# A change to a kernel

A Trainium2 kernel in Tile. Each change is traced through the code before it is run; then its result is given, and at the end why.

## The inputs

From the reference program:

~~~python
D_MODEL = 1024
BATCH = 1
SEQ = 1024
DEPTH = 1
DEC_BATCH = 1
DEC_SEQ = 64
PAST_LEN = 512
CHUNK = 64
N_META = 16
HEAD_DIM = 64
D_ATT = D_MODEL // 2
D_CONV = D_MODEL - D_ATT
N_HEADS = D_ATT // HEAD_DIM
N_KV = 2
GROUP = N_HEADS // N_KV
KV_DIM = N_KV * HEAD_DIM
WINDOW = 128
BAND_CHUNKS = -(-WINDOW // CHUNK) + 1
CONV_W = 31
RMS_EPS = 1e-6
LN_EPS = 1e-5
ATTN_SCALE = HEAD_DIM ** -0.5
SPLIT_IDX = [D_ATT, D_ATT + KV_DIM, D_ATT + 2 * KV_DIM, 2 * D_ATT + 2 * KV_DIM,
             2 * D_ATT + 2 * KV_DIM + 2 * D_CONV]
D_IN = 2 * D_ATT + 2 * KV_DIM + 3 * D_CONV
kernel_name = "hymba_swa_sink_conformer_conv_stream_step"
_drawn_inputs = setup_inputs
def setup_inputs(seed: int = 0) -> dict:
    key = jax.random.key(seed)
    ks = jax.random.split(key, 18)
    rows = min(WINDOW, PAST_LEN)
    f32 = jnp.float32
    nrm = lambda k, shp: jax.random.normal(k, shp, f32)
    return {
        "x_prompt": nrm(ks[0], (BATCH, SEQ, D_MODEL)),
        "x_sample": nrm(ks[1], (DEC_BATCH, DEC_SEQ, D_MODEL)),
        "cache_k": nrm(ks[2], (DEPTH, DEC_BATCH, rows, N_KV, HEAD_DIM)),
        "cache_v": nrm(ks[3], (DEPTH, DEC_BATCH, rows, N_KV, HEAD_DIM)),
        "state_conv": 0.5 * nrm(ks[4], (DEPTH, DEC_BATCH, CONV_W - 1, D_CONV)),
        "meta_tokens": nrm(ks[5], (N_META, D_MODEL)),
        "g_pre": 1.0 + 0.05 * nrm(ks[6], (DEPTH, D_MODEL)),
        "w_in": nrm(ks[7], (DEPTH, D_MODEL, D_IN)) * D_MODEL ** -0.5,
        "sinks": 0.5 * nrm(ks[8], (DEPTH, N_HEADS)),
        "g_att": 1.0 + 0.05 * nrm(ks[9], (DEPTH, D_ATT)),
        "conv_w": nrm(ks[10], (DEPTH, CONV_W, D_CONV)) * CONV_W ** -0.5,
        "ln_g": 1.0 + 0.05 * nrm(ks[11], (DEPTH, D_CONV)),
        "ln_b": 0.02 * nrm(ks[12], (DEPTH, D_CONV)),
        "w_pw": nrm(ks[13], (DEPTH, D_CONV, D_CONV)) * D_CONV ** -0.5,
        "g_conv": 1.0 + 0.05 * nrm(ks[14], (DEPTH, D_CONV)),
        "w_out": nrm(ks[15], (DEPTH, D_ATT + D_CONV, D_MODEL)) * (D_ATT + D_CONV) ** -0.5,
        "g_post": 1.0 + 0.05 * nrm(ks[16], (DEPTH, D_MODEL)),
    }
def setup_inputs(seed=0):
    import zlib
    import numpy as np
    out = dict(_drawn_inputs(seed))
    spreads = {}
    factors = {'sinks': 8.0, 'ln_b': 5.586}
    for name, (base, spread) in spreads.items():
        noise = np.random.default_rng([zlib.crc32(name.encode()), seed]).standard_normal(out[name].shape)
        drawn = base * np.exp(spread * noise) if base else spread * noise
        out[name] = __import__('jax').numpy.asarray(drawn.astype(out[name].dtype))
    for name, factor in factors.items():
        out[name] = (out[name] * factor).astype(out[name].dtype)
    return out
~~~

## The kernel

This version passes the check below.

~~~python
from contextlib import ExitStack, contextmanager
import numpy as np
import concourse.bass as bass
import concourse.tile as tile
from concourse import mybir
from concourse.masks import make_identity
from concourse._compat import with_exitstack
F32 = mybir.dt.float32
F32R = mybir.dt.float32r
AF = mybir.ActivationFunctionType
ALU = mybir.AluOpType
P = 128
D = 1024
SEQ = 1024
DEC = 64
META = 16
NTOK = SEQ + DEC + META
NQ = SEQ + DEC
KT = D // P
HD = 64
NH = 8
W = 31
LEFT = W - 1
UW = LEFT + SEQ + LEFT + DEC
HW = UW - LEFT
SOFF = SEQ + LEFT
CH = ((0, 384), (384, 768), (768, NTOK))
LNC = ((0, 280), (280, 560), (560, 840), (840, HW))
LNR = ((0, 384), (384, 768), (768, HW))
NCHUNK = SEQ // HD
NKEY = 192 + META + 1
RMS_EPS = 1e-6
LN_EPS = 1e-5
QT, AT, BT, GAT, GBT = 0, 4, 8, 12, 16
KM, VM = 20, 21
PW = 22
WORDER = [AT, BT, AT + 1, BT + 1, KM, AT + 2, BT + 2, VM, AT + 3, BT + 3] + [
    QT, QT + 1, QT + 2, QT + 3, GBT, GBT + 1, GBT + 2, GAT, GBT + 3, GAT + 1, GAT + 2, GAT + 3, PW, PW + 1]
@with_exitstack
def layer_kernel(ctx: ExitStack, tc: tile.TileContext, x, x_fm, w_in, w_pw, w_out, vec, g_post,
                 bias_in, cache_kT, cache_k, cache_v, stateT,
                 y_p, y_s, nk_p, nv_p, nc_p, nk_s, nv_s, nc_s):
    nc = tc.nc
    @contextmanager
    def prio(p):
        old = tc.cur_priority
        tc.cur_priority = p
        yield
        tc.cur_priority = old
    keep = tc.keep_in_program_order
    pinned = [True]
    class Engine:
        def __init__(self, engine):
            self.engine = engine
        def __getattr__(self, name):
            op = getattr(self.engine, name)
            def call(*a, **k):
                ins = op(*a, **k)
                return keep(ins) if pinned[0] else ins
            return call
    act, dve, pool = Engine(nc.scalar), Engine(nc.vector), Engine(nc.gpsimd)
    def mm(*a, **k):
        return tc.keep_in_program_order(nc.tensor.matmul(*a, **k))
    def tp(*a, **k):
        return tc.keep_in_program_order(nc.tensor.transpose(*a, **k))
    const = ctx.enter_context(tc.tile_pool(name="const", bufs=1))
    bigp = ctx.enter_context(tc.tile_pool(name="bigp", bufs=1))
    wp = ctx.enter_context(tc.tile_pool(name="wp", bufs=2))
    m4 = ctx.enter_context(tc.tile_pool(name="m4", bufs=2))
    sm = ctx.enter_context(tc.tile_pool(name="sm", bufs=2))
    psum = ctx.enter_context(tc.tile_pool(name="psum", bufs=1, space=bass.MemoryType.PSUM))
    def ps_tile(tag, bufs, name):
        return psum.tile([P, 512], F32, tag=tag, bufs=bufs, name=name)
    def chunks(ap):
        return ap.rearrange("p (c q) -> p c q", q=HD)
    def mm_ps(name):
        return ps_tile("mm", 3, name)
    def qtile(name, shape, dt=F32):
        return sm.tile(list(shape), dt, tag="qb", bufs=1, name=name)
    def slot(tag, name, shape=(P, 1152), dt=F32):
        return m4.tile(list(shape), dt, tag=tag, bufs=4 if tag == "B" else 2, name=name)
    URG = -100000
    ident = const.tile([P, P], F32, name="ident")
    make_identity(nc, ident)
    ones_m = const.tile([P, P], F32, name="ones_m")
    dve.memset(ones_m, 1.0 / 512.0)
    mhalf = const.tile([P, 1], F32, name="mhalf")
    dve.memset(mhalf, -0.5)
    zero = const.tile([P, 1], F32, name="zero")
    dve.memset(zero, 0.0)
    warm = const.tile([P, 1], F32, name="warm")
    act.activation(warm, mhalf, AF.Sigmoid)
    vt = const.tile([P, 28 + 4 * W], F32, name="vec_t")
    bias = const.tile([P, 4, NKEY], F32, name="bias")
    kwh = [[const.tile([P, NKEY + 1], F32R, name=f"kwh{i}_{g}") for g in range(2)] for i in range(2)]
    kwl = [const.tile([P, NKEY + 1], F32R, name=f"kwl{i}") for i in range(2)]
    vB = [const.tile([P, P], F32, name=f"vB{i}") for i in range(2)]
    kTb = sm.tile([P, NTOK], F32, tag="kT", bufs=1, name="kTb")
    vTb = sm.tile([P, NTOK], F32, tag="vT", bufs=1, name="vTb")
    H = const.tile([P, 4, HW], F32, name="H")
    sqc = const.tile([P, HW], F32, name="sqc")
    ra = const.tile([P, 9], F32, name="ra")
    rc = const.tile([P, 9], F32, name="rc")
    g_pre = vt[:, 0:8]
    g_ac = vt[:, 8:16]
    ln_g = vt[:, 16:20]
    ln_b = vt[:, 20:24]
    snk = vt[:, 24:28]
    def conv_w(i, j):
        return vt[:, 28 + i * W + j:29 + i * W + j]
    raws = {}
    halves = {}
    pre = {}
    def load_raw(p, parts=((0, KT),)):
        if p < len(WORDER) and (p not in raws or parts[0][0]):
            m = WORDER[p]
            src = w_in[m] if m < PW else w_pw[m - PW]
            if not parts[0][0]:
                raws[p] = wp.tile([P, KT, P], F32, tag="wraw", bufs=2, name=f"wraw{m}") if p != 2 else None
            for a, b in parts:
                if p == 2:
                    halves[a] = sm.tile([P, 4, P], F32, tag="asq", bufs=2, name=f"wraw{m}_{a}")
                    nc.sync.dma_start(halves[a], src[:, a * P:b * P].rearrange("p (k c) -> p k c", c=P))
                    continue
                nc.sync.dma_start(raws[p][:, a:b], src[:, a * P:b * P].rearrange("p (k c) -> p k c", c=P))
    def split_w(p, on_dve=False, dst=None, a=0, b=KT):
        m = WORDER[p]
        load_raw(p)
        if not a:
            pre[m] = dst or (wp.tile([P, KT, P], F32R, tag="whi", name=f"whi{m}"),
                             wp.tile([P, KT, P], F32R, tag="wlo", name=f"wlo{m}"))
        hi, lo = pre[m]
        raw, hi, lo = halves[a] if p == 2 else raws[p][:, a:b], hi[:, a:b], lo[:, a:b]
        if on_dve:
            dve.tensor_copy(hi, raw)
        else:
            act.activation(hi, raw, AF.Copy)
        pool.tensor_tensor(out=lo, in0=raw, in1=hi.bitcast(F32), op=ALU.subtract)
    def ahead(mi, n):
        p = WORDER.index(mi)
        if n == 0:
            load_raw(p + 2)
        if n == (0 if AT <= mi < BT else 2 if BT <= mi < GAT else 1):
            split_w(p + 1)
    KG = ((0, 3), (3, 6), (6, KT))
    xT = []
    xg = {}
    rbc = {}
    hoff = ((0, 0), (1344, 1344), (0, 384))
    rx = {}
    diag = {}
    Hflat = H.rearrange("p a b -> p (a b)")
    def width(n):
        return CH[n][1] - CH[n][0]
    def load_x(n, g):
        w = width(n)
        a, b = KG[g]
        if g == 0:
            xT.append(bigp.tile([P, KT, 2, w], F32R, tag=f"big{n}", name=f"xT{n}"))
        t = slot(("T", "P", "B")[g], f"x{n}_{g}") if n < 2 else (kTb, vTb, sqc)[g]
        xg[n, g] = t[:, :(b - a) * w].rearrange("p (k t) -> p k t", t=w)
        o = KT * CH[n][0]
        keep(nc.sync.dma_start(xg[n, g], x_fm[:, o + a * w:o + b * w].rearrange("p (k t) -> p k t", t=w)))
    def split_x(n, k):
        hi_x(n, k)
        lo_x(n, k)
    def hi_x(n, k):
        src = xg[n, k // 3][:, k % 3]
        hi = xT[n][:, k, 0, :]
        act.activation(hi, src, AF.Copy, scale=g_pre[:, k:k + 1])
    def lo_x(n, k):
        src = xg[n, k // 3][:, k % 3]
        hi, lo = xT[n][:, k, 0, :], xT[n][:, k, 1, :]
        dve.scalar_tensor_tensor(out=lo, in0=src, scalar=g_pre[:, k:k + 1], in1=hi.bitcast(F32),
                                 op0=ALU.mult, op1=ALU.subtract)
    def rstd_of(dst, ss, r, n):
        dve.tensor_scalar(out=ss[:r, 0:1], in0=ss[:r, 0:1], scalar1=1.0 / n, scalar2=RMS_EPS,
                                op0=ALU.mult, op1=ALU.add)
        pool.tensor_tensor(out=dst[:r], in0=ss[:r, 0:1], in1=mhalf[:r], op=ALU.pow)
    def sq_of(n, k):
        w = width(n)
        o = hoff[n][k // 4] + k * w
        return Hflat[:, o:o + w]
    def square_x(n, g):
        w = width(n)
        a, b = KG[g]
        for k0, k1 in ((a, b),) if n < 2 or g != 1 else ((a, a + 1), (a + 1, b)):
            o = hoff[n][k0 // 4]
            act.activation(Hflat[:, o + k0 * w:o + k1 * w],
                           xg[n, g][:, k0 - a:k1 - a].rearrange("p k t -> p (k t)"), AF.Square)
    def pair_x():
        pool.tensor_tensor(out=sq_of(0, 6), in0=sq_of(0, 6), in1=sq_of(0, 7), op=ALU.add)
    def sum_x(n):
        w = width(n)
        for h in (4, 2, 1):
            o = hoff[n][h // 4] + h * w
            pool.tensor_tensor(out=Hflat[:, :h * w], in0=Hflat[:, :h * w], in1=Hflat[:, o:o + h * w], op=ALU.add)
    def renorm(g):
        a, b = KG[g]
        xf = xg[0, g]
        for k in range(a, b):
            act.activation(xf[:, k - a], xf[:, k - a], AF.Copy, scale=g_pre[:, k:k + 1])
        pool.tensor_tensor(out=xf, in0=xf, in1=rbc[0].unsqueeze(1).broadcast_to([P, b - a, 384]), op=ALU.mult)
    def resplit(g):
        a, b = KG[g]
        xf = xg[0, g]
        hi, lo = xT[0][:, a:b, 0, :], xT[0][:, a:b, 1, :]
        act.activation(hi, xf, AF.Copy)
        pool.tensor_tensor(out=lo, in0=xf, in1=hi.bitcast(F32), op=ALU.subtract)
    def add_x(n, g):
        a, b = KG[g]
        if n == 0:
            b = min(b, 7)
        for k in range(max(a, 1), b):
            dve.tensor_tensor(out=sq_of(n, 0), in0=sq_of(n, 0), in1=sq_of(n, k), op=ALU.add)
    def x_tiles(n):
        w = width(n)
        return [(j, o, min(P, w - o)) for j, o in enumerate(range(0, w, P))]
    def stat_x(n):
        ps = ps_tile("pt", 2, f"xs{n}")
        r = rx[n] = sm.tile([P, 4], F32, tag="rln", bufs=2, name=f"rx{n}")
        dve.memset(r, 1.0)
        for j, o, w in x_tiles(n):
            mm(ps[:w, 2 * j:2 * j + 2], lhsT=sq_of(n, 0)[:, o:o + w], rhs=ones_m[:, 0:2], start=True, stop=True)
        for j, o, w in x_tiles(n):
            dve.tensor_scalar(out=r[:w, j:j + 1], in0=ps[:w, 2 * j:2 * j + 1], scalar1=512.0 / D,
                              scalar2=RMS_EPS, op0=ALU.mult, op1=ALU.add)
        pool.tensor_tensor(out=r[:, :3], in0=r[:, :3], in1=mhalf.broadcast_to([P, 3]), op=ALU.pow)
    def diag_x(n):
        r = rx[n]
        diag[n] = sm.tile([P, 384], F32, tag="gate", bufs=7, name=f"xd{n}")
        for j, o, w in x_tiles(n):
            dve.tensor_scalar(out=diag[n][:, o:o + w], in0=ident[:, :w], scalar1=r[:, j:j + 1],
                              scalar2=512.0, op0=ALU.mult, op1=ALU.mult)
    def bcast_x(n):
        w = width(n)
        ps = ps_tile("pt", 2, f"xr{n}")
        mm(ps[:, :w], lhsT=ones_m, rhs=diag[n][:, :w], start=True, stop=True)
        rbc[n] = ps[:, :w]
        if n == 0:
            rbc[n] = sm.tile([P, 384], F32, tag="gate", bufs=7, name="rbc")
            act.activation(rbc[n], ps[:, :w], AF.Copy)
    def scale_x(n, g):
        a, b = KG[g]
        dve.tensor_tensor(out=xg[n, g], in0=xg[n, g],
                          in1=rbc[n].unsqueeze(1).broadcast_to([P, b - a, width(n)]), op=ALU.mult)
    KS = [(k, s) for k in range(KT) for s in range(3)]
    SK = [(k, s) for k in range(KT) for s in range(2)] + [(k, 2) for k in range(KT)]
    HK = [(k, s) for k in range(KT) for s in (0, 2, 1)]
    def unit(mi, n, done, seq=None, ps=None):
        c0, c1 = CH[n]
        if mi not in (KM, VM) and not (AT <= mi < GAT):
            c1 = min(c1, NQ)
        wd = c1 - c0
        box = []
        first = seq is not None
        seq = seq or (KS if n else SK)
        def step(k, s):
            def go():
                if not box:
                    box.append(ps_tile(ps, 2, f"g{mi}_{n}") if ps else mm_ps(f"g{mi}_{n}"))
                    if not first:
                        ahead(mi, n)
                hi, lo = pre[mi]
                lw, part = ((hi, 0), (hi, 1), (lo, 0))[s]
                mm(box[0][:, :wd], lhsT=lw[:, k, :], rhs=xT[n][:, k, part, :wd],
                   start=((k, s) == seq[0]), stop=((k, s) == seq[-1]))
                if (k, s) == seq[-1]:
                    with prio(URG):
                        done(box[0], n, c0, c1)
            return go
        return [step(k, s) for k, s in seq]
    queue = []
    taps = []
    pace = [8.6, 0]
    def tick():
        if taps:
            pace[1] += 1
            if pace[1] >= pace[0]:
                pace[1] -= pace[0]
                f, j = taps.pop(0)
                f(j)
    def fill(k):
        for _ in range(min(k, len(queue))):
            queue.pop(0)()
            tick()
    def drain():
        fill(len(queue))
    def ucols(c0, c1):
        out = []
        for a, b, off in ((0, SEQ, LEFT), (SEQ, NQ, 2 * LEFT), (NQ, NTOK, LEFT - NTOK)):
            s, e = max(c0, a), min(c1, b)
            if s < e:
                out.append((s, e, s + off))
        return out
    us = {}
    late = []
    def ab_units(i, seqs=(None,) * 3, ps=None):
        out = []
        pas = {}
        def start():
            us[i] = u = slot("B", f"u{i}")
            dve.memset(u[:, 0:LEFT - META], 0.0)
            nc.sync.dma_start(u[:, LEFT + SEQ:LEFT + SEQ + LEFT], stateT[:, i, :])
        def done_a(ps, n, c0, c1):
            if n == 0:
                start()
            pas[n] = ps
        def done_b(pb, n, c0, c1):
            if n or i > 1:
                sg = new_sg(n)
                act.activation(sg[:, :c1 - c0], pb[:, :c1 - c0], AF.Sigmoid)
                glu(sg, n, c0, c1)
                return
            box = []
            def first():
                sg = new_sg(n)
                box.append(sg)
                dve.tensor_tensor(out=sg, in0=pb[:, :384], in1=rbc[0], op=ALU.mult)
                act.activation(sg, sg, AF.Sigmoid)
            def second():
                dve.tensor_tensor(out=box[0], in0=box[0], in1=rbc[0], op=ALU.mult)
                glu(box[0], n, c0, c1)
            late.extend((first, second))
        def new_sg(n):
            return sm.tile([P, 384], F32, tag="gate", bufs=7, name=f"sg{i}_{n}")
        def glu(sg, n, c0, c1):
            u = us[i]
            for s, e, o in ucols(c0, c1):
                dve.tensor_tensor(out=u[:, o:o + e - s], in0=pas[n][:, s - c0:e - c0],
                                        in1=sg[:, s - c0:e - c0], op=ALU.mult)
            if n == 2:
                conv(i)
        for n in range(3):
            out.append((unit(AT + i, n, done_a, seqs[n], None if n else ps),
                        unit(BT + i, n, done_b, seqs[n], None if n else ps)))
        return out
    def conv_outs(i):
        u = us[i]
        ps = ps_tile("pt", 2, f"uo{i}")
        tp(ps[:LEFT, 0:P], u[:, SEQ:SEQ + LEFT], ident)
        tp(ps[:LEFT, P:2 * P], u[:, UW - LEFT:UW], ident)
        so = sm.tile([P, 2 * P], F32, tag="gate", bufs=7, name=f"uso{i}")
        act.activation(so[:LEFT], ps[:LEFT, :2 * P], AF.Copy)
        nc.sync.dma_start(nc_p[:, i * P:(i + 1) * P], so[:LEFT, 0:P])
        nc.sync.dma_start(nc_s[:, i * P:(i + 1) * P], so[:LEFT, P:2 * P])
    def conv(i):
        u = us[i]
        h = H[:, i, :]
        def tap(j):
            if j == 0:
                keep(dve.tensor_scalar(out=h, in0=u[:, 0:HW], scalar1=conv_w(i, 0), scalar2=None,
                                             op0=ALU.mult))
            else:
                keep(dve.scalar_tensor_tensor(out=h, in0=u[:, j:j + HW], scalar=conv_w(i, j), in1=h,
                                                    op0=ALU.mult, op1=ALU.add))
        taps.extend([(tap, j) for j in range(W)])
    def gtile(name):
        return sm.tile([P, 384], F32, tag="gate", bufs=7, name=name)
    rln = {}
    def ln_pre(n):
        a, b = LNR[n]
        hc = H[:, :, a:b]
        t = sqc[:, a:b]
        dve.tensor_tensor(out=t, in0=hc[:, 0], in1=hc[:, 1], op=ALU.add)
        dve.tensor_tensor(out=t, in0=t, in1=hc[:, 2], op=ALU.add)
        dve.tensor_tensor(out=t, in0=t, in1=hc[:, 3], op=ALU.add)
    def ln_mean(n):
        a, b = LNR[n]
        w = b - a
        hc = H[:, :, a:b]
        mu = mm_ps(f"mu{n}")
        mm(mu[:, :w], lhsT=ones_m, rhs=sqc[:, a:b], start=True, stop=True)
        dve.tensor_tensor(out=hc, in0=hc, in1=mu[:, :w].unsqueeze(1).broadcast_to([P, 4, w]),
                                op=ALU.subtract)
        v = sqc[:, a:b]
        act.activation(v, hc[:, 0], AF.Square)
        for i in range(1, 4):
            q = gtile(f"vq{n}_{i}")[:, :w]
            act.activation(q, hc[:, i], AF.Square)
            pool.tensor_tensor(out=v, in0=v, in1=q, op=ALU.add)
    def ln_tiles(n):
        a, b = LNR[n]
        return [(j, o, min(P, b - a - o)) for j, o in enumerate(range(0, b - a, P))]
    def ln_var(n):
        a, b = LNR[n]
        ps = mm_ps(f"var{n}")
        r = rln[n] = sm.tile([P, 4], F32, tag="rln", bufs=2, name=f"rln{n}")
        dve.memset(r, 1.0)
        for j, o, w in ln_tiles(n):
            mm(ps[:w, 2 * j:2 * j + 2], lhsT=sqc[:, a + o:a + o + w], rhs=ones_m[:, 0:2], start=True, stop=True)
        for j, o, w in ln_tiles(n):
            dve.tensor_scalar(out=r[:w, j:j + 1], in0=ps[:w, 2 * j:2 * j + 1], scalar1=LN_EPS,
                                    scalar2=None, op0=ALU.add)
        nt = len(ln_tiles(n))
        pool.tensor_tensor(out=r[:, :nt], in0=r[:, :nt], in1=mhalf.broadcast_to([P, nt]), op=ALU.pow)
    def ln_diag(n):
        a, b = LNR[n]
        d = sqc[:, a:b]
        for j, o, wt in ln_tiles(n):
            dve.tensor_scalar(out=d[:, o:o + wt], in0=ident[:, :wt], scalar1=rln[n][:, j:j + 1],
                                    scalar2=512.0, op0=ALU.mult, op1=ALU.mult)
    def ln_scale(n):
        a, b = LNR[n]
        w = b - a
        hc = H[:, :, a:b]
        ps = mm_ps(f"rstd{n}")
        mm(ps[:, :w], lhsT=ones_m, rhs=sqc[:, a:b], start=True, stop=True)
        dve.tensor_tensor(out=hc, in0=hc, in1=ps[:, :w].unsqueeze(1).broadcast_to([P, 4, w]),
                                op=ALU.mult)
    def ln_silu(n):
        a, b = LNC[n]
        w = b - a
        hc = H[:, :, a:b]
        for i in range(4):
            keep(act.activation(H[:, i, a:b], H[:, i, a:b], AF.Silu, scale=ln_g[:, i:i + 1],
                                      bias=ln_b[:, i:i + 1]))
        zh = slot("T", f"zh{n}", (P, 4, 280), F32R)
        zl = slot("P", f"zl{n}", (P, 4, 280), F32R)
        dve.tensor_copy(zh[:, :, :w], hc)
        dve.tensor_tensor(out=zl[:, :, :w], in0=hc, in1=zh[:, :, :w].bitcast(F32),
                                op=ALU.subtract)
        return zh, zl
    def pointwise(n, wpw):
        a, b = LNC[n]
        w = b - a
        zh, zl = zs[n]
        for m in range(4):
            hi, lo = wpw[m // 2]
            off = 4 * (m % 2)
            ps = mm_ps(f"pw{n}_{m}")
            for s, (lw, z) in enumerate(((hi, zh), (lo, zh), (hi, zl))):
                for k in range(4):
                    mm(ps[:, :w], lhsT=lw[:, off + k, :], rhs=z[:, k, :w],
                       start=(k == 0 and s == 0), stop=(k == 3 and s == 2))
            with prio(URG):
                dve.tensor_tensor(out=H[:, m, a:b], in0=ps[:, :w], in1=gbs[m][:, a:b], op=ALU.mult)
                if m == 0:
                    act.activation(sqc[:, a:b], ps[:, :w], AF.Square)
                else:
                    t = sm.tile([P, 384], F32, tag="gate", bufs=7, name=f"csq{n}_{m}")
                    act.activation(t[:, :w], ps[:, :w], AF.Square)
                    pool.tensor_tensor(out=sqc[:, a:b], in0=sqc[:, a:b], in1=t[:, :w], op=ALU.add)
    def row_rstd(src, r, dst, name):
        ps = mm_ps(name)
        for o in range(0, P, r):
            mm(ps[o:o + r, 0:2], lhsT=src, rhs=ones_m[:, 0:2], start=True, stop=True)
        r = P
        t = sm.tile([P, 1], F32, tag="rr", bufs=2, name=name + "t")
        dve.tensor_scalar(out=t[:r], in0=ps[:r, 0:1], scalar1=RMS_EPS, scalar2=None,
                                op0=ALU.add)
        pool.tensor_tensor(out=dst[:r], in0=t[:r], in1=mhalf[:r], op=ALU.pow)
    asq = {}
    kb = HD + META
    att = {}
    kqs = {}
    def split_keys(i, src, a, b):
        for g in range(2):
            gs = slice(g * HD, (g + 1) * HD)
            os = slice((1 - g) * HD, (2 - g) * HD)
            act.activation(kwh[i][g][gs, a:b], src[gs], AF.Copy)
            act.activation(kwh[i][g][os, a:b], src[gs], AF.Copy)
            pool.tensor_tensor(out=kwl[i][gs, a:b], in0=src[gs], in1=kwh[i][g][gs, a:b].bitcast(F32),
                                    op=ALU.subtract)
    def att_prep(c, i):
        if c == NCHUNK:
            split_keys(i, kc, 0, P)
            split_keys(i, kTb[:, SEQ:NQ], P, 192)
        else:
            lo = max(0, P - HD * c)
            split_keys(i, kTb[:, c * HD - P + lo:c * HD + HD], lo, 192)
        qs = sm.tile([P, 2, 4, HD], F32R, tag="qs", bufs=2, name=f"qs{c}")
        for g in range(2):
            gs = slice(g * HD, (g + 1) * HD)
            os = slice((1 - g) * HD, (2 - g) * HD)
            act.activation(qs[gs, g], qb[gs, c], AF.Copy)
            pool.tensor_tensor(out=qs[os, g], in0=qb[gs, c], in1=qs[gs, g].bitcast(F32), op=ALU.subtract)
        kqs[c] = (kwh[i], kwl[i], qs)
    def att_scores(c):
        sample = c == NCHUNK
        lo = 0 if sample else max(0, P - HD * c)
        ka = P - lo
        t0 = c * HD
        kh, kl, qs = kqs.pop(c)
        sps = [ps_tile("s", 2, f"s{c}_{g}") for g in range(2)]
        for j in range(2):
            out = [sps[g][:, j * 256 + lo:j * 256 + NKEY + 1] for g in range(2)]
            qj = qs[:, :, 2 * j:2 * j + 2, :].rearrange("p g t q -> p g (t q)")
            for g in range(2):
                mm(out[g], lhsT=qj[:, g], rhs=kh[g][:, lo:], start=True, stop=False)
            for g in range(2):
                gs = slice(g * HD, (g + 1) * HD)
                mm(out[g], lhsT=qj[gs, g], rhs=kl[gs, lo:], start=False, stop=True)
        T = slot("T", f"T{c}", (P, 4, NKEY))
        st = sm.tile([P, 12], F32, tag="st", bufs=2, name=f"st{c}")
        att[c] = (sample, lo, ka, t0, T)
        for j in range(2):
            for g in range(2):
                i = 2 * g + j
                keep(dve.tensor_tensor_reduce(
                    out=T[:, i, lo:], in0=sps[g][:, j * 256 + lo:j * 256 + NKEY],
                    in1=bias[:, i, lo:], scale=-0.125, scalar=3.0e38, op0=ALU.add, op1=ALU.min,
                    accum_out=st[:, i:i + 1]))
        def exps():
            for i in (0, 2, 1, 3):
                act.activation(T[:, i, lo:], T[:, i, lo:], AF.Exp, scale=-1.0,
                               bias=st[:, i:i + 1], accum_out=st[:, 4 + i:5 + i])
        def norm():
            keep(dve.reciprocal(st[:, 8:12], st[:, 4:8]))
            for i in range(4):
                keep(dve.tensor_scalar(out=T[:, i, lo:], in0=T[:, i, lo:],
                                             scalar1=st[:, 8 + i:9 + i], scalar2=None, op0=ALU.mult))
        return exps, norm
    def att_transpose(c):
        sample, lo, ka, t0, T = att[c]
        pt = slot("P", f"PT{c}", (P, 2, 512))
        if ka:
            pa = ps_tile("pt", 2, f"pa{c}")
            for i in range(4):
                tp(pa[:ka, i * P:(i + 1) * P], T[:, i, lo:P], ident)
            act.activation(pt[:ka, 0, :], pa[:ka, :], AF.Copy)
        pb = ps_tile("pt", 2, f"pb{c}")
        for i in range(4):
            tp(pb[:kb, i * P:(i + 1) * P], T[:, i, P:P + kb], ident)
        if (sample or c<8):
            act.activation(pt[:kb, 1, :], pb[:kb, :], AF.Copy)
        else:
            dve.tensor_copy(pt[:kb, 1, :], pb[:kb, :])
        vps = ps_tile("av", 1, f"vps{c}")
        vb = vB[c % 2]
        va = None
        if sample:
            va = vcache
        elif ka:
            tp(vps[:ka, P:2 * P], vTb[:, t0 - P + lo:t0], ident)
            va = sm.tile([P, P], F32, tag="va", bufs=2, name=f"va{c}")
        tp(vps[:HD, 0:P], vTb[:, t0:t0 + HD], ident)
        act.activation(vb[:HD], vps[:HD, 0:P], AF.Copy)
        if ka and not sample:
            act.activation(va[:ka], vps[:ka, P:2 * P], AF.Copy)
        att[c] += (pt, va, vb)
    def att_values(c):
        sample, lo, ka, t0, T, pt, va, vb = att[c]
        av = ps_tile("av", 1, f"av{c}")
        for part in range(2):
            for g in range(2):
                if part == 0 and ka:
                    mm(av[g * HD:(g + 1) * HD, :256], lhsT=va[:ka, g * HD:(g + 1) * HD],
                       rhs=pt[:ka, 0, g * 256:(g + 1) * 256], start=True, stop=False)
                if part == 1:
                    mm(av[g * HD:(g + 1) * HD, :256], lhsT=vb[:kb, g * HD:(g + 1) * HD],
                       rhs=pt[:kb, 1, g * 256:(g + 1) * 256], start=(ka == 0), stop=True)
        av4 = av[:, :256].rearrange("p (t q) -> p t q", t=4)
        act.activation(qb[:, c], av4, AF.Copy)
        Tt = c // 2
        if Tt not in asq:
            asq[Tt] = sm.tile([P, 4, P], F32, tag="asq", bufs=2, name=f"asq{Tt}")
        o = (c % 2) * HD
        act.activation(asq[Tt][:, :, o:o + HD], qb[:, c], AF.Square)
        if c % 2 or sample:
            w = HD if sample else P
            s = asq[Tt]
            pool.tensor_tensor(out=s[:, 0:2, :w], in0=s[:, 0:2, :w], in1=s[:, 2:4, :w], op=ALU.add)
            pool.tensor_tensor(out=s[:, 0, :w], in0=s[:, 0, :w], in1=s[:, 1, :w], op=ALU.add)
    def att_stats(Tt):
        w = HD if Tt == 8 else P
        row_rstd(asq[Tt][:, 0, :w], w, ra[:, Tt:Tt + 1], f"ra{Tt}")
    warm_ps = ps_tile("av", 1, "warm_ps")
    for _ in range(14):
        mm(warm_ps[:, :P], lhsT=ident, rhs=ident, start=True, stop=True)
    keep(nc.sync.dma_start(vt, vec))
    h1, h2 = (0, 4), (4, KT)
    load_x(0, 0)
    load_raw(0, [h1])
    load_raw(1, [h1])
    load_x(0, 1)
    load_raw(0, [h2])
    load_raw(1, [h2])
    load_x(0, 2)
    wq = qtile("wq", (P, 4, KT, P), F32R)
    split_x(0, 0)
    split_w(0, b=4)
    split_x(0, 1)
    split_w(1, True, b=4)
    split_x(0, 2)
    (a0, b0), (a1, b1) = ([list(u) for u in zip(*ab_units(i, (SK, KS, KS) if i else (SK, HK, HK), (None, "s")[i]))]
                          for i in range(2))
    def run(*units, at={}):
        for i, fs in enumerate(zip(*units)):
            for f in at.get(i, ()):
                f()
            for f in fs:
                f()
                tick()
    def call(f, *a, **k):
        return lambda: f(*a, **k)
    def by(u, m):
        return [lambda fs=u[i:i + m]: [f() for f in fs] for i in range(0, len(u), m)]
    S, N, L, H_, L_ = split_x, scale_x, call, hi_x, lo_x
    run(by(a0[0][:2 * KT], 2), by(b0[0][:2 * KT], 2), at={
        0: [L(square_x, 0, 0)],
        1: [L(add_x, 0, 0), L(S, 0, 3), L(S, 0, 4)],
        2: [L(split_w, 0, a=4), L(S, 0, 5), L(split_w, 1, True, a=4)],
        4: [L(S, 0, 6), L(S, 0, 7), L(square_x, 0, 1)],
        5: [L(square_x, 0, 2), L(load_raw, 2, [h1, h2]), L(load_x, 1, 0),
            L(load_x, 1, 1), L(load_x, 1, 2), L(load_raw, 3, [h1, h2]), L(add_x, 0, 1)],
        6: [L(pair_x)],
        7: [L(split_w, 2, dst=(wq[:, 0], wq[:, 1]), b=4), L(add_x, 0, 2)]})
    run(a0[0][2 * KT:])
    for g in range(3):
        load_x(2, g)
    run(b0[0][2 * KT:], at={
        3: [L(stat_x, 0)], 4: [L(split_w, 2, a=4), L(square_x, 1, 0), L(add_x, 1, 0)], 6: [L(square_x, 1, 1)]})
    run(a1[0], at={
        2: [L(square_x, 1, 2), L(diag_x, 0)],
        3: [L(add_x, 1, 1)],
        8: [L(bcast_x, 0), L(add_x, 1, 2), L(split_w, 3, dst=(wq[:, 2], wq[:, 3]), b=4)] + [L(square_x, 2, g) for g in range(3)],
        21: [L(stat_x, 1), late.pop(0), L(split_w, 3, a=4)],
        22: [L(diag_x, 1), late.pop(0)]})
    load_raw(4)
    load_raw(5)
    run(b1[0], at={
        0: [L(sum_x, 2)],
        8: [L(bcast_x, 1), L(N, 1, 0), L(H_, 1, 0), L(H_, 1, 1), L(N, 1, 1), L(L_, 1, 0), L(L_, 1, 1)],
        16: [L(S, 1, 2)]})
    run(by(a0[1], 3), by(b0[1], 3), at={
        0: [L(S, 1, 3), L(H_, 1, 4), L(H_, 1, 5), L(N, 1, 2), L(L_, 1, 4), L(L_, 1, 5)],
        1: [L(H_, 1, 6), L(H_, 1, 7)], 3: [L(stat_x, 2), L(L_, 1, 6), L(L_, 1, 7)], 4: [L(diag_x, 2)],
        5: [L(bcast_x, 2), L(N, 2, 0), L(S, 2, 0), L(S, 2, 1), L(N, 2, 1)]})
    run(by(a0[2], 3), by(b0[2], 3), at={
        0: [L(S, 2, 2), L(S, 2, 3)], 1: [L(S, 2, 4), L(S, 2, 5), L(renorm, 0)],
        2: [L(N, 2, 2), L(S, 2, 6), L(S, 2, 7)], 5: late, 7: [L(resplit, 0), L(renorm, 1)]})
    run(a1[1], at={4: [L(split_w, 4)], 12: [L(resplit, 1), L(renorm, 2)]})
    run(b1[1])
    run(a1[2], at={8: [L(resplit, 2)]})
    run(b1[2])
    qb = qtile("qb", (P, NCHUNK + 1, 4, HD))
    keep(nc.sync.dma_start(bias, bias_in))
    for t in range(4):
        dve.tensor_scalar(out=bias[:, t, NKEY - 1:NKEY], in0=snk[:, t:t + 1], scalar1=8.0,
                                scalar2=None, op0=ALU.mult)
    kc = sm.tile([P, P], F32, tag="asq", bufs=2, name="kc")
    keep(nc.sync.dma_start(kc, cache_kT))
    vcache = sm.tile([P, P], F32, tag="va", bufs=2, name="vcache")
    keep(nc.sync.dma_start(vcache, cache_v))
    keep(nc.sync.dma_start(nk_s[0:64], cache_k[64:128]))
    keep(nc.sync.dma_start(nv_s[0:64], cache_v[64:128]))
    def add_ab(i):
        pace[0] = 9
        for ua, ub in ab_units(i):
            queue.extend(ua + ub)
    def add_kv(mi, dst):
        pace[0] = 8.6
        for n in range(3):
            queue.extend(unit(mi, n, lambda ps, n, c0, c1: act.activation(
                dst[:, c0:c1], ps[:, :c1 - c0], AF.Copy)))
    def add_q(t):
        for n in range(3):
            queue.extend(unit(QT + t, n, lambda ps, n, c0, c1: act.activation(
                qb[:, c0 // HD:c1 // HD, t, :], chunks(ps[:, :c1 - c0]), AF.Copy)))
    gbs = {}
    def add_gb(t):
        def done(ps, n, c0, c1):
            if n == 0:
                gbs[t] = slot("B", f"gb{t}")
                pool.memset(gbs[t][:, SEQ:SOFF], 0.0)
            for s, e, o in ((c0, min(c1, SEQ), c0), (max(c0, SEQ), c1, SOFF)):
                if s < e:
                    act.activation(gbs[t][:, o:o + e - s], ps[:, s - c0:e - c0], AF.Copy)
        for n in range(3):
            queue.extend(unit(GBT + t, n, done))
    gas = []
    def gate_att(ready):
        for g in [g for g in gas if all(c in ready for c in range(g[2] // HD, g[3] // HD))]:
            gas.remove(g)
            t, n, c0, c1, gt = g
            keep(act.activation(gt[:, :c1 - c0], gt[:, :c1 - c0], AF.Silu))
            dst = qb[:, c0 // HD:c1 // HD, t, :]
            pool.tensor_tensor(out=dst, in0=dst, in1=chunks(gt[:, :c1 - c0]), op=ALU.mult)
    def add_ga(t):
        def done(ps, n, c0, c1):
            gt = sm.tile([P, 384], F32, tag="gate", bufs=7, name=f"ga{t}_{n}")
            act.activation(gt[:, :c1 - c0], ps[:, :c1 - c0], AF.Copy)
            gas.append((t, n, c0, c1, gt))
        for n in range(3):
            queue.extend(unit(GAT + t, n, done))
    add_kv(KM, kTb)
    fill(24)
    conv_outs(0)
    fill(36)
    conv_outs(1)
    drain()
    add_ab(2)
    drain()
    add_kv(VM, vTb)
    fill(60)
    conv_outs(2)
    drain()
    add_ab(3)
    fill(24)
    for i in range(2):
        split_keys(i, kTb[:, NQ:NTOK], 192, 208)
        for t in kwh[i] + [kwl[i]]:
            pool.tensor_copy(t[:, 208:], zero.broadcast_to([P, 2]))
    mps = ps_tile("pt", 2, "mps")
    tp(mps[:META, :P], vTb[:, NQ:NTOK], ident)
    for i in range(2):
        act.activation(vB[i][64:64 + META], mps[:META, :P], AF.Copy)
    ops_ = ps_tile("pt", 2, "ops")
    tp(ops_[:, 0:P], kTb[:, SEQ - P:SEQ], ident)
    tp(ops_[:, P:2 * P], vTb[:, SEQ - P:SEQ], ident)
    tp(ops_[:HD, 2 * P:3 * P], kTb[:, SEQ:NQ], ident)
    tp(ops_[:HD, 3 * P:4 * P], vTb[:, SEQ:NQ], ident)
    so = slot("P", "kvo", (P, 512))
    act.activation(so[:, 0:256], ops_[:, 0:256], AF.Copy)
    act.activation(so[:HD, 256:512], ops_[:HD, 256:512], AF.Copy)
    nc.sync.dma_start(nk_p, so[:, 0:P])
    nc.sync.dma_start(nv_p, so[:, P:2 * P])
    nc.sync.dma_start(nk_s[64:128], so[:HD, 2 * P:3 * P])
    nc.sync.dma_start(nv_s[64:128], so[:HD, 3 * P:4 * P])
    drain()
    pace[0] = 8.6
    for t in range(4):
        add_q(t)
    fill(60)
    conv_outs(3)
    drain()
    for add, t in ((add_gb, 0), (add_gb, 1), (add_gb, 2), (add_ga, 0), (add_gb, 3), (add_ga, 1),
                   (add_ga, 2), (add_ga, 3)):
        add(t)
    order = [NCHUNK] + list(range(NCHUNK))
    fill(0)
    pace[0] = 12
    fill(8)
    att_prep(order[0], 0)
    fill(16)
    L0, GATE, REST = 10, (13, 15), 60
    for i in range(max(len(order) + 1, L0 + 7)):
        left = len(order) + 1 - i
        quota = (max(24, -(-(len(queue) - REST) // left)) if i else 40) if left > 0 else 26
        n = i - L0
        if i == 2:
            pace[0] = 10
        if i < len(order):
            exps, norm = att_scores(order[i])
        if i + 1 < len(order):
            att_prep(order[i + 1], (i + 1) % 2)
        fill((32 if i == 1 else 4) if left > 0 else 0)
        if 0 < i <= len(order):
            att_transpose(order[i - 1])
        if i < len(order):
            exps()
        if i in GATE:
            gate_att(order[:i - 1])
        fill(8 if left > 0 else 4)
        if n == 0:
            while taps:
                f, j = taps.pop(0)
                f(j)
        for step, d in ((ln_pre, 0), (ln_diag, 2)):
            if n - d in (0, 2, 4):
                step((n - d) // 2)
        if i < len(order):
            norm()
        fill(8 if left > 0 else 4)
        if 0 < i <= len(order):
            att_values(order[i - 1])
        if i == len(order):
            split_w(len(WORDER) - 1, on_dve=True, dst=[sm.tile([P, KT, P], F32R, tag=t, bufs=1, name=f"w1{t}")
                                          for t in ("kT", "vT")])
        if 3 <= i < len(order) + 3:
            c = order[i - 3]
            if c % 2 or c == NCHUNK:
                att_stats(c // 2)
        for step, d in ((ln_mean, 0), (ln_var, 1), (ln_scale, 2)):
            if n - d in (0, 2, 4):
                fill(2)
                step((n - d) // 2)
        fill((quota - 20 if left > 0 else 8) - (2 if 0 <= n <= 6 else 0))
    pinned[0] = False
    zs = {n: ln_silu(n) for n in range(2)}
    for i in range(4):
        keep(act.activation(gbs[i][:, :HW], gbs[i][:, :HW], AF.Silu))
    gate_att(order)
    drain()
    gate_att(order)
    for n in range(4):
        if 0 < n < 3:
            zs[n + 1] = ln_silu(n + 1)
        pointwise(n, [pre[PW], pre[PW + 1]])
    att_stats(7)
    DVEHI = (0,1,2, 3)
    wo = {}
    order = [4, 5, 6, 7, 0, 1, 2, 3]
    for pz in range(3):
        ks = order[3 * pz:3 * pz + 3]
        bt = bigp.tile([P, len(ks), 2, D], F32R, tag=f"big{pz}", name=f"wo{pz}")
        for i, k in enumerate(ks):
            wo[k] = (bt[:, i, 0, :], bt[:, i, 1, :])
            m = 1 if 3 * pz + i not in (2,) else 2
            for h in range(m):
                c = slice(h * D // m, (h + 1) * D // m)
                raw = (wp.tile([P, D], F32, tag="wraw", bufs=2, name=f"woraw{k}") if m == 1 else
                       sm.tile([P, D // 2], F32, tag="qs", bufs=2, name=f"woraw{k}_{h}"))
                nc.sync.dma_start(raw, w_out[k, :, c])
                hi, lo = (t[:, c] for t in wo[k])
                if k in DVEHI:
                    dve.tensor_scalar(out=hi, in0=raw, scalar1=g_ac[:, k:k + 1], scalar2=None, op0=ALU.mult)
                else:
                    act.activation(hi, raw, AF.Copy, scale=g_ac[:, k:k + 1])
                dve.scalar_tensor_tensor(out=lo, in0=raw, scalar=g_ac[:, k:k + 1],
                                         in1=hi.bitcast(F32), op0=ALU.mult, op1=ALU.subtract)
    gp = slot("B", "gpost", (P, D))
    nc.sync.dma_start(gp, g_post.broadcast_to([P, D]))
    def merged(T):
        r = P if T < 8 else HD
        h0 = T * P if T < 8 else SOFF
        mh = wp.tile([P, KT, P], F32R, tag="whi", name=f"mh{T}")
        ml = wp.tile([P, KT, P], F32R, tag="wlo", name=f"ml{T}") if T < 8 else mh[:, :, r:]
        for half in range(2):
            d = mh[:, 4 * half:4 * half + 4, :r]
            dl = ml[:, 4 * half:4 * half + 4, :r]
            if half:
                src = H[:, :, h0:h0 + r]
            else:
                src = qb[:, 2 * T:2 * T + r // HD].rearrange("p c t q -> p t c q")
                d = d.rearrange("p t (c q) -> p t c q", q=HD)
                dl = dl.rearrange("p t (c q) -> p t c q", q=HD)
            act.activation(d, src, AF.Copy)
            dve.tensor_tensor(out=dl, in0=src, in1=d.bitcast(F32), op=ALU.subtract)
        return mh, ml
    def parts(T, mh, ml, half):
        steps = ((P, ml, 0), (P, mh, 1), (P, mh, 0)) if T < 8 else ((HD, mh, 1), (P, mh, 0))
        out = [(k, m, lw, wo[k][i]) for k in range(4 * half, 4 * half + 4) for m, lw, i in steps]
        out.insert(0, out.pop(len(steps) - 1))
        return [u + (i == 0, i == len(out) - 1) for i, u in enumerate(out)]
    def rc_rstd(T):
        r = P if T < 8 else HD
        h0 = T * P if T < 8 else SOFF
        row_rstd(sqc[:, h0:h0 + r], r, rc[:, T:T + 1], f"rc{T}")
    for T in (0, 1, 8, 2, 3, 4, 5, 6, 7):
        t0 = T * P
        r = P if T < 8 else HD
        mh, ml = merged(T)
        xi = slot("T", f"xr{T}", (P, D))
        nc.sync.dma_start(xi[:r], x[t0:t0 + r])
        y = slot("B", f"y{T}", (P, D))
        junk = sm.tile([P, 512], F32, tag="asq", bufs=2, name=f"yj{T}")
        ss = sm.tile([P, 6], F32, tag="yss", bufs=3, name=f"yss{T}")
        cuts = [0, 512, 1024] if T < 7 or T == 8 else [0, 512, 768, 1024]
        for j, (j0, j1) in enumerate(zip(cuts, cuts[1:])):
            js = slice(j0, j1)
            for half in (1, 0):
                ps = mm_ps(f"y{T}_{j}_{half}")[:, :j1 - j0]
                for k, m, lw, rh, st, sp in parts(T, mh, ml, half):
                    mm(ps[:m], lhsT=lw[:, k, :m], rhs=rh[:, js], start=st, stop=sp)
                if T == 0 and j < 2 and half == 1:
                    rc_rstd(8 * j)
                if j == 1 and half == 0 and T < 7:
                    rc_rstd(T + 1)
                with prio(URG):
                    if half == 1:
                        act.activation(y[:, js], ps, AF.Copy, scale=rc[:, T:T + 1])
                    else:
                        dve.scalar_tensor_tensor(out=y[:, js], in0=ps, scalar=ra[:, T:T + 1],
                                                       in1=y[:, js], op0=ALU.mult, op1=ALU.add)
            if T == 8:
                act.activation(junk[:r], y[r:P, js], AF.Copy)
                dve.tensor_tensor(out=y[:r, js], in0=y[:r, js], in1=junk[:r], op=ALU.add)
            act.activation(junk[:r, :j1 - j0], y[:r, js], AF.Square, accum_out=ss[:r, j:j + 1])
            if j:
                dve.tensor_tensor(out=ss[:r, 0:1], in0=ss[:r, 0:1], in1=ss[:r, j:j + 1], op=ALU.add)
            if j1 == D:
                rstd_of(ss[:, 5:6], ss, r, D)
            dve.tensor_tensor(out=y[:r, js], in0=y[:r, js], in1=gp[:r, js], op=ALU.mult)
        o = slot("P", f"o{T}", (P, D))
        dst = y_p[t0:t0 + r] if T < 8 else y_s
        for j in range(1 if T < 7 else 2):
            js = slice(0, D) if T < 7 else slice(512 * j, 512 * j + 512)
            dve.scalar_tensor_tensor(out=o[:r, js], in0=y[:r, js], scalar=ss[:r, 5:6], in1=xi[:r, js],
                                           op0=ALU.mult, op1=ALU.add)
            nc.sync.dma_start(dst[:, js], o[:r, js])
_OUTS = [(1024, 1024), (64, 1024), (128, 128), (128, 128), (30, 512),
         (128, 128), (128, 128), (30, 512)]
_SHAPES = [(1, 1024, 1024), (1, 64, 1024), (1, 1, 128, 2, 64), (1, 1, 128, 2, 64),
           (1, 1, 30, 512), (1, 1, 128, 2, 64), (1, 1, 128, 2, 64), (1, 1, 30, 512)]
def _head_cols(base):
    return [np.r_[base + 64 * t:base + 64 * t + 64, base + 64 * (t + 4):base + 64 * (t + 4) + 64]
            for t in range(4)]
def _plain_cols(base, n):
    return [np.arange(base + 128 * i, base + 128 * (i + 1)) for i in range(n)]
def _layout(inputs):
    f = {k: np.asarray(v) for k, v in inputs.items()}
    x = np.concatenate([f["x_prompt"][0], f["x_sample"][0], f["meta_tokens"]], axis=0)
    w = f["w_in"][0].reshape(8, 128, -1)
    cols = (_head_cols(0) + _plain_cols(1280, 4) + _plain_cols(1792, 4) + _head_cols(768)
            + _plain_cols(2304, 4) + _plain_cols(512, 2))
    w_in = np.stack([w[:, :, c].transpose(1, 0, 2).reshape(128, 1024) for c in cols])
    hrow = np.concatenate(_head_cols(0))
    orow = np.concatenate([hrow, np.arange(512, 1024)])
    w_out = f["w_out"][0][orow].reshape(8, 128, 1024)
    pw = f["w_pw"][0].reshape(4, 128, 2, 2, 128)
    w_pw = pw.transpose(2, 1, 3, 0, 4).reshape(2, 128, 1024)
    fm = lambda a: a.reshape(-1, 128).T
    sinks = f["sinks"][0].reshape(4, 2)
    vec = np.concatenate([
        fm(f["g_pre"][0]), fm(f["g_att"][0][hrow]), fm(f["g_conv"][0]), fm(f["ln_g"][0]),
        fm(f["ln_b"][0]), np.repeat(sinks.T, 64, axis=0),
        f["conv_w"][0].reshape(31, 4, 128).transpose(2, 1, 0).reshape(128, 124)], axis=1)
    bias = np.zeros((2, 64, 4, NKEY), np.float32)
    dist = np.abs(np.arange(64)[:, None] + 128 - np.arange(192)[None, :]).astype(np.float32)
    for i in range(4):
        for h2 in range(2):
            bias[h2, :, i, :192] = -8.0 * 2.0 ** -(2 * i + h2 + 1) * dist
    st = f["state_conv"][0, 0].reshape(30, 4, 128).transpose(2, 1, 0)
    ck = f["cache_k"][0, 0].reshape(128, 128)
    cv = f["cache_v"][0, 0].reshape(128, 128)
    xk = x.T.reshape(KT, P, NTOK).transpose(1, 0, 2)
    x_fm = np.concatenate([xk[:, :, a:b].reshape(P, -1) for a, b in CH], axis=1)
    return [x, x_fm, w_in, w_pw, w_out, vec, f["g_post"].reshape(1, 1024),
            bias.reshape(128, 4, NKEY), ck.T, ck, cv, st]
_IN_NAMES = ["x", "x_fm", "w_in", "w_pw", "w_out", "vec", "g_post", "bias", "cache_kT", "cache_k",
             "cache_v", "stateT"]
def kernel(**inputs):
    import concourse.bacc as _bacc
    from concourse.bass_utils import run_bass_kernel_spmd as _run
    nc = _bacc.Bacc("TRN2", target_bir_lowering=False, num_devices=1)
    arrays, args = {}, []
    for name, a in zip(_IN_NAMES, _layout(inputs)):
        a = np.ascontiguousarray(a)
        arrays[f"in_{name}_dram"] = a
        args.append(nc.dram_tensor(f"in_{name}_dram", a.shape, mybir.dt.from_np(a.dtype),
                                   kind="ExternalInput").ap())
    for i, shape in enumerate(_OUTS):
        args.append(nc.dram_tensor(f"out_{i}_dram", shape, F32, kind="ExternalOutput").ap())
    with tile.TileContext(nc) as tc:
        layer_kernel(tc, *args)
    r = _run(nc, [arrays], core_ids=[0])
    return tuple(np.asarray(r.results[0][f"out_{i}_dram"]).reshape(s) for i, s in enumerate(_SHAPES))
~~~

## The check

Each version is built for the chip and then run in the instruction-level simulator with its race detector on. The run must end, and the outputs must be finite and agree with the reference within bounds. A version can fail by a data race, a semaphore race, a deadlock, NaN or inf, wrong values, a read of memory that it has not written, or a refusal by the build. The simulator fills memory that was never written with NaN and refuses most reads of bytes that still belong to an earlier tile. Tile gives a tile its slot at its first write; tiles of one tag take their slots in the order in which the code first writes them, while other ready work may be reordered; a deadlock over slots is found when the kernel is built.

## Change 1, to the kernel above

~~~diff
--- before.py
+++ after.py
@@ -734,13 +734,13 @@
     fill(8)
     att_prep(order[0], 0)
     fill(16)
-    L0, GATE, REST = 10, (13, 15), 60
+    L0, GATE, REST = 11, (13, 15), 60
     for i in range(max(len(order) + 1, L0 + 7)):
         left = len(order) + 1 - i
         quota = (max(24, -(-(len(queue) - REST) // left)) if i else 40) if left > 0 else 26
         n = i - L0
         if i == 2:
-            pace[0] = 10
+            pace[0] = 12
         if i < len(order):
             exps, norm = att_scores(order[i])
         if i + 1 < len(order):
~~~

### Trace

1. Hunks. Line one moves `L0` from 10 to 11: the tap flush and `ln_pre/mean/var/diag/scale` shift one trip, touching H, sqc, tags "mm", "gate", "rln". Line two moves `pace[0]` from 10 to 12 from trip 2: conv taps (DVE, reading u3 in tag "B", writing H) are spread wider. No shape or tag changes.

2. Does the loop still cover the LN steps? `range(max(len(order)+1, L0+7))` is max(18, 18) = 18 trips. n runs to 6 at i=17, so `ln_mean` falls at 11, 13, 15, `ln_var` at 12, 14, 16, `ln_diag`/`ln_scale` at 13, 15, 17. All three chunks are done before `ln_silu`.

3. Queue consumption. The queue is 8×72 = 576 steps: gb0, gb1, gb2, ga0, gb3, ga1, ga2, ga3. 24 are gone before the loop; i=0 takes 40 (64 total), i=1 takes 27+28 (119). From i=2 the quota is 25 per trip: 294 at the end of i=8, 319 at i=9, 344 at i=10, 369 at i=11.

4. "gate" tag, 7 slots: can `vq` tiles starve? At i=11 three ga0 tiles plus three `vq` make 6. At i=13 `gate_att` retires ga0_0 and ga1_0; ga0_1, ga0_2, ga1_1 plus three make 6. At i=15 ga0_2, ga1_2, ga2_0 plus three make 6. At loop end (519 consumed) five are live. Seven slots suffice.

5. Do the taps finish before anything needs u3's slot? Ticks up to the end of Q, over 124 taps: conv(0) appears with 1 tick left, then 96 ticks from a1[1] to b1[2], then 72 for KM: 169 at 8.6 gives 19, residue 5.6. `add_ab(2)`: 144 at 9 gives 16, residue 5.6. VM: 72 at 8.6 gives 9, residue 0.2. `add_ab(3)`: 16, residue 0.2. Q: 288 at 8.6 gives 33, residue 4.4. Sum 93, so exactly the 31 taps of conv(3) remain. At pace 12, 119 ticks give 10, residue 3.4; 21 remain when trip 2 starts.

6. Completion of those 21. Pace 10: the last comes at 119 + 210 − 3.4, step 326, inside i=10's `fill(8)` that precedes `norm()` (steps 324–331). Pace 12: the last would come at 119 + 252 − 3.4, step 368. By the flush point of i=11 step 356 is reached, tap 20 has gone, and `while taps` issues the last one there.

7. Who wants u3's slot? Tag "B" has `bufs=4`. First writes run x0_2, x1_2, u0, u1, u2, u3, gb0, gb1, gb2, gb3. The gb tiles stay live to `pointwise`, so gb0–gb2 take the places of u0–u2, and gb3 can only take u3's. u3 is read by every tap of conv(3), j=30 included.

8. Where is gb3 first written? In `done` for n == 0: `pool.memset(gbs[t][:, SEQ:SOFF], 0.0)`, then `act.activation(gbs[t][:, o:o + e - s], ...)`. That is step 288+24 = 312, in the third fill of i=9 (306 to 314). `pinned` is True, so Pool and ACT keep program order: all later work on both sits behind the release of u3.

9. Does DVE reach tap 30 without later ACT or Pool work? DVE order is kept too (`keep(dve.scalar_tensor_tensor(...))`). Between step 312 and the new last tap DVE must run i=10's `norm()`: `keep(dve.reciprocal(st[:, 8:12], st[:, 4:8]))`. It reads sums from i=10's `exps()`, ACT instructions after the blocked gb3 copy. A second link: i=11's `tensor_tensor_reduce` needs `att_prep` issued at i=10, whose ACT and Pool ops also come after the blocked writes.

10. Is that a cycle on every schedule? gb3 write → waits for u3 release → tap 30 on DVE → behind `norm()` of i=10 → needs `exps()` of i=10 on ACT → behind the gb3 copy. Every edge is a slot, data or kept-order edge; `prio(URG)` removes none of them. At pace 10 the last tap preceded that `norm()`, and i=10's scores used an `att_prep` issued in i=9 before step 312, so the loop was open.

11. Remaining places: "mm" gains `ra`, `mu`, `rstd` on the same odd trips, but each is drained by earlier-issued DVE reads. "rln" with two slots still sees `ln_diag(n)` before `ln_var(n+1)`.

12. Weighing: the slot cycle over "B" is certain and found when the kernel is built, before any numeric check. The forecast is a deadlock.

Verdict before the run: it deadlocks (chance of passing: 4 in 100).

### Result

The version deadlocked.

~~~text
DeadlockException: Deadlock detected!
Tile wraw15_2902 (needed by I-2903, InstDMACopy from kernel.py::125) is waiting for a slot of tag 'wraw' of pool 'wp' (bufs=2); all of that tag's slots are held by wraw13_2330, wraw14_2610.
Tile gb3_2701 (needed by I-2702, InstMemset from kernel.py::58) is waiting for a slot of tag 'B' of pool 'm4' (bufs=4); all of that tag's slots are held by gb0_1727, gb1_1883, gb2_2133, u3_1112.
Tile vps8_2775 (needed by I-2776, InstMatmult from kernel.py::65) is waiting for a slot of tag 'av' of pool 'psum' (bufs=1); all of that tag's slots are held by av7_2711.
If the tiles on a line above must be live at the same time, raise bufs= for their tag or give some of them another tag.
  line 936, in kernel: with tile.TileContext(nc) as tc:
~~~

## Trying a fix

Steps 8 to 10 hold: gb3_2701 waits in tag 'B' behind gb0, gb1, gb2 and u3_1112; wraw15 and vps8 wait downstream. The last taps must precede trip 10's `norm()`; flushing at `n == -1` ensures that and keeps both changed values.

~~~diff
--- before.py
+++ after.py
@@ -754,5 +754,5 @@
             gate_att(order[:i - 1])
         fill(8 if left > 0 else 4)
-        if n == 0:
+        if n == -1:
             while taps:
                 f, j = taps.pop(0)
~~~

With L0 at 11 the flush falls in trip 10, after step 331 and before `norm()`. At pace 12, 17 of the 21 taps have gone and four are flushed, so DVE releases u3 without waiting for ACT work behind gb3. The LN steps still start in trip 11. Their new place beside `att_stats` loads tags 'mm' and 'gate', where the count peaks at six of seven slots. That leaves a small risk. Chance of passing: 90 in 100.

The patched version passed the check.

The run confirms that flushing in trip 10 removes the cycle over tag 'B' for the check, and that no second fault follows; the patched version was not run on a chip. Both changed values stay. It gives up the flush's move to trip 11 and the spacing of the last four taps. "Must" holds only with `gb3` first written at step 312: writing it later is another place. The six of seven slots belong to 'gate'; 'mm' has three.

## Why change 1 failed

The rule is that a slot's last reader must not stand, in an engine's kept order, behind work that can only run after the first write that waits for that slot. It comes from the stated slot order plus the code's kept order.

Before the change two things protected these lines. At pace 10 the last tap came at step 326, and with `L0` at 10 the flush followed step 331; both precede that `norm()`. By the arithmetic either old value alone suffices, though neither was run alone.

On a chip. The build stops while the instructions are being ordered, so no program exists and nothing reaches a chip.

The trace in hindsight. Steps 8 to 10 decided it, and they hold: `gb3` at step 312, kept order on ACT and DVE, and the last tap behind i=10's `norm()`. Recounting gives the trace's numbers: 93 taps by the end of Q, 119 steps with residue 3.4, last taps due at 326 and 368, and 519 steps consumed at the end. The patched version bears out a flush before trip 10's `norm()`, since it passes with pace 12 and `L0` 11 both kept. The 'wraw' and 'av' waits were not foreseen, but by the code they sit on the same stall, and both went with it. The patched version also agrees with steps 4 and 11, which found enough slots in "gate" and "rln".

To carry over. When a change slows or postpones work that is issued by a counter, recount where its last read of a tile falls against the first write of the tile that has to take its slot. Then check whether the engine carrying that last read must first pass something queued in kept order behind the blocked write.
